# A change to a kernel

A Trainium2 kernel in raw Bass. Each change is traced through the code before it is run; then its result is given, and at the end why.

## The inputs

From the reference program:

~~~python
D_MODEL = 1024
BATCH = 1
SEQ = 1024
DEPTH = 2
HEAD_DIM = 64
ROPE_THETA = 10000.0
RMS_EPS = 1e-6
MIX_HALF = D_MODEL // 2
A_HEADS = MIX_HALF // HEAD_DIM
A_KV_HEADS = 2
IDX_HEADS = 8
IDX_DIM = 64
DSA_TOPK = 256
Q_BLOCK = 128
B_HEAD_DIM = 128
B_HEADS = MIX_HALF // B_HEAD_DIM
B_CHUNK = 64
C_WIDTH = MIX_HALF
C_BLOCKS = 8
C_BLOCK_W = C_WIDTH // C_BLOCKS
CONV_WIDTH = 4
RG_C = 8.0
D_HEADS = MIX_HALF // HEAD_DIM
D_KV_HEADS = 2
WINDOW = 128
MLP_HIDDEN = 4 * D_MODEL
N_EVEN = (DEPTH + 1) // 2
N_ODD = DEPTH // 2
EVEN_SPLITS = (A_HEADS * HEAD_DIM, A_KV_HEADS * HEAD_DIM, A_KV_HEADS * HEAD_DIM,
               IDX_HEADS * IDX_DIM, IDX_DIM, IDX_HEADS,
               MIX_HALF, MIX_HALF, MIX_HALF, MIX_HALF)
ODD_SPLITS = (C_WIDTH, C_WIDTH, D_HEADS * HEAD_DIM, D_KV_HEADS * HEAD_DIM, D_KV_HEADS * HEAD_DIM)
kernel_name = 'hybrid_dsa_hgrn2_rglru_swa_trunk'
~~~

The reference program's inputs, by name, type and shape:

~~~text
x: float32 [1, 1024, 1024]
positions: int32 [1, 1024]
norm_mix_g: float32 [2, 1024]
norm_mlp_g: float32 [2, 1024]
even_w_in: float32 [1, 1024, 3400]
even_w_out: float32 [1, 1024, 1024]
a_q_norm_g: float32 [1, 64]
a_k_norm_g: float32 [1, 64]
b_lb_logits: float32 [2, 512]
b_out_norm_g: float32 [1, 128]
odd_w_in: float32 [1, 1024, 1792]
odd_w_out: float32 [1, 1024, 1024]
c_conv_w: float32 [1, 4, 512]
c_conv_b: float32 [1, 512]
c_rgate_w: float32 [1, 8, 64, 64]
c_rgate_b: float32 [1, 512]
c_igate_w: float32 [1, 8, 64, 64]
c_igate_b: float32 [1, 512]
c_lambda: float32 [1, 512]
d_q_norm_g: float32 [1, 64]
d_k_norm_g: float32 [1, 64]
d_sinks: float32 [1, 8]
mlp_w_up: float32 [2, 1024, 4096]
mlp_w_down: float32 [2, 4096, 1024]
~~~

## The kernel

This version passes the check below. Parts that the changes do not touch are left out, as marked.

~~~python
from contextlib import ExitStack
import math
import numpy as np
import concourse.bass as bass
from concourse import mybir
ALU = mybir.AluOpType
ACT = mybir.ActivationFunctionType
AX_X = mybir.AxisListType.X
F32 = mybir.dt.float32
F32R = mybir.dt.float32r
BF16 = mybir.dt.bfloat16
F16 = mybir.dt.float16
# ... lines 13 to 16 left out
P = 128
S = 1024
D = 1024
T = S // P
KC = D // P
HT = S // 2
HID = 4 * D
HD = 64
# ... lines 25 to 27 left out
BIG = 1e30
MLP_GROUP = 4
MLP_ITERS = HID // P // MLP_GROUP
S_UNITS, S_SUMS, S_ITERS = 4 + 7, 4 * 7, MLP_ITERS - 1
# ... lines 32 to 36 left out
R_GMIX, R_GMLP, R_CONVB, R_RB, R_IB, R_LAM, R_CONVW, R_LB, R_GB, R_AQ, R_AK, R_DQ, R_DK = (
    0, 16, 32, 36, 40, 44, 48, 64, 72, 73, 74, 75, 76)
N_ROWS = 77
# ... lines 40 to 49 left out
    def link(self, instruction):
        self.wait(self.mark(instruction))
def build(nc, a, inv_freq, out):
    with ExitStack() as ctx:
        base = (nc.sbuf_base + 31) // 32 * 32
        KB = 1024
        def at(name, off, shape, dt=F32):
            return nc.alloc_sbuf_tensor_at(name, shape, dt, offset=base + off)
        def sem(name):
            return ctx.enter_context(nc.semaphore(name))
        R_H, R_WH, R_WL, R_RAW, R_X, R_U, R_C = 0, 64 * KB, 96 * KB, 128 * KB, 136 * KB, 168 * KB, 200 * KB
        M1, M2 = R_WH + 16 * KB, R_WL + 16 * KB
        h_hi = at("h_hi", R_H, [P, KC, S], F32R)
        h_lo = at("h_lo", R_H + 32 * KB, [P, KC, S], F32R)
        w_hi = at("w_hi", R_WH, [P, 8, 1024], F32R)
        w_lo = at("w_lo", R_WL, [P, 8, 1024], F32R)
        w_raw = at("w_raw", R_RAW, [P, 2, 1024])
        x = at("x_res", R_X, [P, T, D])
        u_hi = at("u_hi", R_U, [P, MLP_GROUP, S], F32R)
        u_lo = at("u_lo", R_U + 16 * KB, [P, MLP_GROUP, S], F32R)
# ... lines 70 to 84 left out
        ident, head_ones, rot = const("ident", 128), const("head_ones", 128), const("rot", 128)
        lmask = at("lmask", co[0], [P, 7, P], I8)
        cbias = const("cbias", 256)
        cT = const("cT", N_ROWS)
# ... lines 89 to 92 left out
        lb, oml = const("lb", 4), const("oml", 4)
# ... lines 94 to 96 left out
        mx, es = const("mx", 32), const("es", 24)
# ... lines 98 to 105 left out
        SCOFF = [0, 128]
        for q in range(2, T + 1):
            SCOFF.append(SCOFF[-1] + q * P)
        score = at("score", R_X, [P, SCOFF[T]])
# ... lines 110 to 119 left out
        tkc, tkb, cnt, kth, sfl, thr, need, keep = (
# ... lines 121 to 132 stand in the diff
        t2 = at("t2", M2 + 8 * KB, [P, 2, HT])
# ... lines 134 to 143 left out
        QS0 = at("QS0", R_H + 24 * KB, [P, 2, 2, 512], F32R)
        PH0 = at("PH0", R_H + 48 * KB, [P, 3, 512], F32R)
        PF0, PL0 = ([at(f"{n}0_{i}", R_H + (54 + 2 * i) * KB, [P, 512], dt) for i in range(3)]
# ... lines 147 to 162 stand in the diff
        klT = at("klT", R_U + 12 * KB, [P, 512])
        St = at("St", R_U + 14 * KB, [P, 512])
        ek = at("ek", R_C, [P, 512])
        qe = at("qe", R_C + 2 * KB, [P, 512])
# ... lines 167 to 188 left out
        ps = ctx.enter_context(nc.psum_tensor("ps", [P, 8, 512], F32))
        signs = at("signs", R_X, [P, 1024], I8)
        scr_v = nc.dram_tensor("scr_v", (P, T, 512), F32, kind="Internal").ap()
        scr_g = nc.dram_tensor("scr_g", (P, 4, S), F32, kind="Internal").ap()
# ... lines 193 to 214 left out
        U_OUT0 = len(MIX0)
# ... lines 216 to 221 left out
        def slot_of(n):
            if n < U_OUT0:
                return n % 4
            if n < U_MLP0:
                return n - U_OUT0
            if n < U_MIX1:
                return LAST_SLOTS[n - U_MIX1] if n >= U_MIX1 - 8 else None
            if n < U_OUT1:
                return (n - U_MIX1) % 4
            if n < U_MLP1:
                return (n - U_OUT1) % 4
            return LAST_SLOTS[n - U_ALL] if n >= U_ALL - 8 else None
# ... lines 234 to 260 left out
        w_hi_ready, w_ready = sem("w_hi_ready"), sem("w_ready")
        x_landed = [sem(f"x_landed{t}") for t in range(T)]
        own_act, own_dve, own_pool = sem("own_act"), sem("own_dve"), sem("own_pool")
# ... lines 264 to 276 stand in the diff
        iq_moved = [sem("iq_moved0"), sem("iq_moved1")]
        sg_saved = [sem("sg_saved0"), sem("sg_saved1")]
        att = {n: sem(n) for n in (
            "k_hi", "k_lo", "v_hi", "v_lo", "blanks", "q_turned", "q_scaled", "q_hi", "q_lo",
            "mx_done", "mx_read", "m_ready", "diag_ready", "st_done", "p_hi", "p_lo", "pv_done",
            "o_copied", "o_norm", "o_hi", "o_lo")}
        sink_arg, sink_exp, x_saved = (sem(n) for n in ("sink_arg", "sink_exp", "x_saved"))
        z_turned, z_inverted, z_spread = (sem(n) for n in ("z_turned", "z_inverted", "z_spread"))
        rq_spread, forget_ready = sem("rq_spread"), sem("forget_ready")
        q_copied = [[sem(f"q_copied{l}_{i}") for i in range(n)] for l, n in enumerate((2, 3))]
        hg = {n: sem("hg_" + n) for n in (
            "diff", "exp", "prod", "att", "att_read", "kl_arg", "kl_exp", "kl", "kl_turned", "klT", "qe_exp", "qe",
            "last_exp", "o", "o_sq", "o_ss", "o_sd", "o_norm", "o_turned", "o_full", "o_hi", "o_lo", "s_done",
            "s_ready")}
        chunk_moved = [sem(f"chunk_moved{i}") for i in range(4)]
# ... lines 292 to 298 stand in the diff
        HG_SLOTS = 7 * T + R_LOW + 1
# ... lines 300 to 305 stand in the diff
            return t.rearrange("p (h c) -> p h c", h=4)
        H_MIX0 = 0
# ... lines 308 to 314 stand in the diff
        ROPE1 = [(k, j, hf) for k, j, _ in MIX1 if k in ("dq", "dk") for hf in range(2)]
        def rope_index(layer, kind, j, hf):
            return ROPE0.index((kind, j, hf)) if layer == 0 else len(ROPE0) + ROPE1.index((kind, j, hf))
        def sq_index(layer, kind, j, hf):
            order = [r for r in (ROPE0, ROPE1)[layer] if r[0] in ("aq", "ak", "dq", "dk")]
            return 10 * layer + order.index((kind, j, hf))
        def unit_used(n):
# ... lines 322 to 328 stand in the diff
            if n < U_OUT1:
# ... lines 330 to 369 left out
        OC_FIRST, OC_SUMS, OC_TILES = 8, 16, (4, 5, 6, 7, 0, 1, 2, 3)
# ... lines 371 to 406 left out
        def block_outputs(layer, q, g=None):
# ... lines 408 to 517 left out
        def _(pool):
# ... lines 519 to 526 left out
            def split_high(n, extra=None):
                pool.wait_ge(raw_landed[n % 2], landed[n])
                for used in last_uses(n):
                    pool.wait_ge(*used)
                if extra is not None:
                    pool.wait_ge(*extra)
                k = slot_of(n)
                g.tensor_scalar(w_hi[:, k, :], w_raw[:, n % 2, :], 1.0, None, ALU.mult).then_inc(w_hi_ready, 1)
            def split_low(n):
                k = slot_of(n)
                pool.wait_ge(w_hi_ready, n + 1)
                g.tensor_tensor(w_lo[:, k, :], w_raw[:, n % 2, :], w_hi[:, k, :].bitcast(F32),
                                ALU.subtract).then_inc(w_ready, 1)
# ... lines 540 to 597 left out
            def spread_scales(layer, q):
# ... lines 599 to 603 left out
                g.tensor_scalar(rqb[layer][:, q % 2, :].rearrange("p (h c) -> p h c", c=HD),
                                rq[:, 8 * q:8 * q + 8].unsqueeze(2).to_broadcast((P, 8, HD)),
                                1.0, None, ALU.mult).then_inc(rq_spread, 1)
# ... lines 607 to 616 stand in the diff
# ... lines 617 to 624 left out
            def attention(layer, PF, PH, PL, diag):
                Z = EARLIER[layer]
                def diagonal(u):
# ... lines 628 to 633 left out
# ... lines 634 to 642 stand in the diff
# ... lines 643 to 648 left out
                    if u is not None and u % 2:
                        q = u // 2
                        dst = block_outputs(layer, q)
                        pool.wait_ge(att["o_hi"], Z["o_hi"] + q + 1)
                        g.tensor_tensor(h_lo[dst], o_den[dst], h_hi[dst].bitcast(F32), ALU.subtract) \
                            .then_inc(att["o_lo"], 1)
# ... lines 655 to 697 stand in the diff
# ... lines 698 to 708 left out
            pool.wait_ge(v_turned, N_VALUES)
            attention(1, PF1, PH1, PL1, diag1)
            split_mlp(1)
# ... lines 712 to 719 stand in the diff
        def _(act):
            own = Count(act, own_act)
            s = nc.scalar
            def norm(phase):
                def high(t):
                    for b in range(2):
# ... lines 726 to 738 stand in the diff
                    act.wait_ge(*x_ready(phase, t))
                    own.link(s.activation(h_lo[:, :, t * P:(t + 1) * P], x[:, t, :].rearrange("p (k c) -> p k c", k=KC),
# ... lines 741 to 963 left out
            def round_weights(n):
                if n in (4, U_MIX1 + 4):
                    act.wait_ge(w_ready, n)
                act.wait_ge(raw_landed[n % 2], landed[n])
                for used in last_uses(n):
                    act.wait_ge(*used)
                s.activation(w_hi[:, slot_of(n), :], w_raw[:, n % 2, :], ACT.Copy).then_inc(w_hi_ready, 1)
# ... lines 971 to 1017 left out
            for kind, j, _ in MIX0[11:]:
# ... lines 1019 to 1022 left out
                for hf in range(2):
# ... lines 1024 to 1026 left out
                    if kind == "bi":
# ... lines 1028 to 1032 left out
                        s.activation(tmpB[:, 1, :], ps[:, 5, :], ACT.Copy).then_inc(v_ready, 1)
                        nv += 1
                        nb += 1
                        act.wait_ge(v_ready, nv)
# ... lines 1037 to 1045 stand in the diff
                        if j >= 1:
                            act.wait_ge(sg_saved[hf], 16 * j)
                        s.activation(tmpB[:, hf, :], src, ACT.Silu).then_inc(proj_free, 1)
# ... lines 1049 to 1057 left out
            act.wait_ge(proj_free, H_MLP0)
            attention(0, qT, QS0, kT, KS0, va, VH0, PF0, PH0)
# ... lines 1060 to 1071 stand in the diff
                    tk, B = slice(c * P, (c + 1) * P), 1 << l
                    e = cl[:, n % RING, :].rearrange("p (b j) -> p b j", j=2 * B)
# ... lines 1074 to 1076 left out
                    if l == L_KL_EXP:
                        act.wait_ge(hg["kl_arg"], c + 1)
                        s.activation(ek[:], ek[:], ACT.Exp, scale=-1.0).then_inc(hg["kl_exp"], 1)
# ... lines 1080 to 1090 stand in the diff
                            act.wait_ge(hg["s_done"], c)
                        s.activation(klT[:], ps[:, 4, :], ACT.Copy).then_inc(hg["klT"], 1)
# ... lines 1093 to 1102 left out
                        .then_inc(hg["o_sd"], 1)
# ... lines 1104 to 1113 stand in the diff
            act.wait_ge(down_done, G_OUT1)
# ... lines 1115 to 1175 left out
        def _(dve):
# ... lines 1177 to 1190 left out
            def norm_low(phase, t):
                for b in range(2):
                    dve.wait_ge(n_hi, 16 * phase + 2 * t + b + 1)
# ... lines 1194 to 1221 stand in the diff
            dve.wait_ge(gain_landed, 16)
# ... lines 1223 to 1386 left out
            for n in range(LEVELS):
# ... lines 1388 to 1415 left out
                else:
                    link(v.tensor_scalar(need[:, lg], tkc[:, lg], -1.0, -0.5, ALU.mult, ALU.add))
                    for q in LONG:
# ... lines 1419 to 1421 left out
                        part = slice(SCOFF[q], SCOFF[q] + (q + 1) * P)
                        link(v.scalar_tensor_tensor(out=low_keys[q][:], in0=halves(score[:, part], I16, 1), scalar=need[:, i:i + 1],
# ... lines 1424 to 1432 stand in the diff
            link(v.tensor_tensor(thr[:, 0:NB], tkb[:, 0:NB], sfl[:, 0:NB], ALU.mult))
            v.memset(need[:], 0.0).then_inc(thr_ready, 1)
            dve.wait_ge(thr_ready, 1)
            def choose_keys(q, part):
# ... lines 1437 to 1449 left out
                if part == 3:
                    link(v.scalar_tensor_tensor(out=blk, in0=blk, scalar=thr[:, i:i + 1], in1=eq,
# ... lines 1452 to 1458 stand in the diff
                    dve.wait_ge(att["q_hi"], Z["q_hi"] + 2 * q + 2)
# ... lines 1460 to 1575 left out
            attention(0, qT, QS0, QL0, kT, KS0, va, VH0, VL0, identb0, nearb0)
            dve.wait_ge(b_ready, 8)
# ... lines 1578 to 1599 stand in the diff
                    dve.wait_ge(hg["last_exp"], d + 1)
                    dve.wait_ge(hg["o"], d + 1)
                    for h in range(4):
                        hs = slice(h * P, (h + 1) * P)
# ... lines 1604 to 1613 left out
                    v.tensor_reduce(ss[:, 0:4], heads(ps[:, 7, :]), AX_X, ALU.add).then_inc(hg["o_ss"], 1)
                d = after_chunk(n, R_NORM)
# ... lines 1616 to 1636 stand in the diff
                    if l == 0:
# ... lines 1638 to 1643 left out
                        if c == 0:
                            dve.wait_ge(masks_ready, 7)
                    i = 8 * c + l + 1
                    dve.wait_ge(hg["att"], i + 1)
# ... lines 1648 to 1654 stand in the diff
                    dve.wait_ge(u_hi_ready, 7 * i + (u0 + (2, 1, 3)[k]))
                    o = S_OPERAND[k]
                    v.tensor_tensor(uo_lo[o][:], source, uo_hi[o][:].bitcast(F32), ALU.subtract).then_inc(u_ready, 1)
# ... lines 1658 to 1756 left out
            add_and_norm(3, G_OUT1 + 16)
            mlp_by_halves(1)
# ... lines 1759 to 1765 stand in the diff
            def turn(phase, t):
                bufs = XN[phase]
                buf = bufs[t % len(bufs)]
                pe.wait_ge(n_xn, 8 * phase + t + 1)
                for b in range(2):
# ... lines 1771 to 1777 stand in the diff
                (ah, al), (bh, bl) = lhs, rhs
                t_.matmul(out_, ah, bh, start=first, stop=False)
                t_.matmul(out_, ah, bl, start=False, stop=False)
                return t_.matmul(out_, al, bh, start=False, stop=last)
            def project(p, slot, hf, between=None):
                for k in range(KC):
                    if between is not None:
                        between(k)
                    ws, hs = slice(k * P, (k + 1) * P), slice(hf * HT, (hf + 1) * HT)
# ... lines 1787 to 1789 left out
            def project_unit_half(p, n, hf, between=None):
                if hf == 0:
                    pe.wait_ge(w_ready, n + 1)
# ... lines 1793 to 1814 stand in the diff
                pe.wait_ge(w_ready, n0 + 8)
                pe.wait_ge(x_added, g0)
                pe.wait_ge(att["o_copied"], 4 * T)
                for t in range(T + 2):
                    if t < T:
# ... lines 1820 to 1826 stand in the diff
                h0, g0, n0, u0, _, _ = mlp_base(layer)
                with pe.Fori(0, S_ITERS) as i:
# ... lines 1829 to 1853 left out
            def down_last(layer, turns=None):
                _, g0, n0, u0, _, _ = mlp_base(layer)
                g1, n1, u1 = g0 + S_SUMS * S_ITERS, n0 + S_UNITS * S_ITERS, u0 + 7 * S_ITERS
                pe.wait_ge(w_ready, n1 + 8)
                pe.wait_ge(u_ready, u1 + 7)
# ... lines 1859 to 1865 stand in the diff
                r = rope_index(layer, kind, j, hf)
                pe.wait_ge(proj_free, p + 1)
# ... lines 1868 to 2071 left out
            for n in range(HG_SLOTS):
                c, l = divmod(n, 7)
                if c < T:
                    tk = slice(c * P, (c + 1) * P)
                    for i in ([8 * c] if l == 0 else []) + [8 * c + l + 1]:
# ... lines 2077 to 2094 stand in the diff
                        ins.then_inc(hg["kl_turned"], 1)
                d = after_chunk(n, R_OUT)
                if d is not None:
                    pe.wait_ge(hg["att_read"], 8 * (d + 1))
                    pe.wait_ge(hg["qe"], d + 1)
# ... lines 2100 to 2127 stand in the diff
            pe.wait_ge(proj_free, H_MIX1)
# ... lines 2129 to 2191 left out
~~~

## The check

Each version is built for the chip and then run in the instruction-level simulator with its race detector on. The run must end, and the outputs must be finite and agree with the reference within bounds. A version can fail by a data race, a semaphore race, a deadlock, NaN or inf, wrong values, a read of memory that it has not written, or a refusal by the build. The simulator fills memory that was never written with NaN and refuses most reads of bytes that still belong to an earlier tile.

## Change 1, to the kernel above

~~~diff
--- before.py
+++ after.py
@@ -121,12 +121,13 @@
             small(n, 8, I32 if n == "keep" else F32) for n in ("tkc", "tkb", "cnt", "kth", "sfl", "thr", "need", "keep"))
         qT = at("qT", R_U, [P, 4, S])
         iqT = at("iqT", R_U + 16 * KB, [P, 4, S])
-        kf = at("kf", R_U + 16 * KB, [P, 4, S])
+        KQ = (M2 - M1) // 4
+        kq = at("kq", M1, [P, 2 * (KQ + HD)])
+        kf, qf = (kq[:, o:o + T * 512].rearrange("p (c f) -> p c f", c=T) for o in (0, KQ))
         cosT = at("cosT", M1, [P, S])
         sinT = at("sinT", M1 + 4 * KB, [P, S])
         rl = at("rl", M1 + 8 * KB, [P, 2, HT])
-        bT = at("bT", M1, [P, 4, S])
-        qf = at("qf", M2, [P, 4, S])
+        bT = at("bT", R_U + 16 * KB, [P, 4, S])
         vtmp = at("vtmp", M2 + 12 * KB, [P, HT])
         xg = at("xg", M2, [P, 2, HT])
         sq = at("sq", M2 + 4 * KB, [P, 2, HT])
@@ -147,16 +148,12 @@
                     for n, dt in (("PF", F32), ("PL", F32R)))
         o_sum, o_den = at("o_sum", R_H, [P, KC, S]), at("o_den", R_H + 32 * KB, [P, KC, S])
         QL0 = at("QL0", R_U, [P, 4, S], F32R)
-        rqb = [at("rqb0", M1 + 12 * KB, [P, 2, 512]), at("rqb1", R_X + 28 * KB, [P, 2, 512])]
+        rqb = [at("rqb0", R_U + 16 * KB, [P, 2, 512]), at("rqb1", R_X + 28 * KB, [P, 2, 512])]
         VH0, VL0 = (at(n, R_X + o * KB, [P, T, 3, HD], F32R) for n, o in (("VH0", 18), ("VL0", 24)))
         diag0 = at("diag0", R_H + 60 * KB, [P, 3, 512], BF16)
         identb0 = at("identb0", R_X + 30 * KB, [P, P + 2], BF16)
         nearb0 = at("nearb0", R_X, [P, 2 * P], BF16)
         chosen = {q: at(f"chosen{q}", R_X + 4 * SCOFF[q - 1], [P, (q + 1) * P], BF16) for q in range(2, T)}
-        vB = at("vB", R_X, [P, T, 512])
-        sbg = at("sbg", R_X + 16 * KB, [P, 4, S])
-        qh = at("qh", R_H + 16 * KB, [P, 4, S])
-        bh = at("bh", R_H + 48 * KB, [P, 4, S])
         RING = 4
         cl = at("cl", R_U, [P, RING, 512])
         acc = at("acc", R_U + 8 * KB, [P, 2, 512])
@@ -264,13 +261,13 @@
         (const_landed, cs_saved, cs_landed, consts_built, tables_arg, tables_ready, ct_turned, ct_ready, small_arg,
          small_exp, n_sd, n_xn, n_turned, n_hi, n_lo, proj_done, proj_free, down_done, x_added, u_hi_ready, u_squared, u_ready,
          rot_done, rot_read, rope_done, sq_used, sdq_ready, sdk_ready, rq_ready, iw_turned, iw_ready, ik_copied,
-         v_turned, v_ready, sc_done, sc_read, sc_added, thr_ready, level_ready, level_counted, signs_back, gain_landed, vb_saved, lf_ready, b_ready, vb_landed, sg_landed, keys_chosen,
+         v_turned, v_ready, sc_done, sc_read, sc_added, thr_ready, level_ready, level_counted, signs_back, gain_landed, vb_saved, lf_ready, b_ready, keys_chosen,
          masks_ready, gw_zero, gw_landed, conv_done, gate_done, gate_read, a_ready, frac_ready, root_ready, oc_ready,
          oc_hi, oc_lo, out_saved) = (sem(n) for n in (
              "const_landed cs_saved cs_landed consts_built tables_arg tables_ready ct_turned ct_ready small_arg "
              "small_exp n_sd n_xn n_turned n_hi n_lo proj_done proj_free down_done x_added u_hi_ready u_squared u_ready "
              "rot_done rot_read rope_done sq_used sdq_ready sdk_ready rq_ready iw_turned iw_ready ik_copied "
-             "v_turned v_ready sc_done sc_read sc_added thr_ready level_ready level_counted signs_back gain_landed vb_saved lf_ready b_ready vb_landed sg_landed keys_chosen "
+             "v_turned v_ready sc_done sc_read sc_added thr_ready level_ready level_counted signs_back gain_landed vb_saved lf_ready b_ready keys_chosen "
              "masks_ready gw_zero gw_landed conv_done gate_done gate_read a_ready frac_ready root_ready oc_ready "
              "oc_hi oc_lo out_saved").split())
         ik_hi, ik_lo, iq_hi, iq_lo = (sem(n) for n in ("ik_hi", "ik_lo", "iq_hi", "iq_lo"))
@@ -292,7 +289,7 @@
         block = ctx.enter_context(nc.Block())
         N_CONST_DMAS = 16
         N_VALUES = 2 * (1 + 4 + 1)
-        L_KL_ARG, L_KL_EXP, L_KL_PROD, L_KL_TURN, L_KL_COPY = 0, 2, 3, 3, 6
+        L_KL_ARG, L_KL_EXP, L_KL_PROD, L_KL_TURN, L_KL_COPY = 0, 2, 3, 4, 6
         L_QE_EXP, L_QE_PROD, L_LAST, L_SPLIT = 4, 5, 6, 6
         R_OUT, R_SQUARE, R_STATE, R_ROOT, R_NORM, R_TURN, R_GATE, R_HIGH, R_LOW = 1, 4, 5, 6, 7, 6, 9, 10, 11
         READ_LAG = 3
@@ -300,6 +297,16 @@
         def after_chunk(n, r):
             c, rem = divmod(n - r - 7, 7)
             return c if rem == 0 and 0 <= c < T else None
+        def chunk_values(t, c):
+            return t[:, 4:8, c * P:(c + 1) * P]
+        def of_chunk(t, c):
+            return t[:, c, :].rearrange("p (h c) -> p h c", h=4)
+        def by_chunks(t, j, hf):
+            return t[:, 4 * hf:4 * hf + 4, j * P:(j + 1) * P]
+        def in_chunks(ap):
+            return ap.rearrange("p (c t) -> p c t", c=4)
+        OA_SLOTS = [7 * c + l for c in range(2, T) for l in (0, 2)] + [7 * T + l for l in (0, 2, 4, 5)]
+        OA_LAG = 3
         def chunk_landed(c):
             return chunk_moved[min(c, 2) + c // 4], 32 * (1, 1, 2, 4)[min(c, 2) + c // 4]
         def heads(t):
@@ -308,7 +315,7 @@
         H_MLP0 = 2 * len(MIX0)
         H_MIX1 = H_MLP0 + 2 * MLP_GROUP * MLP_ITERS
         H_MLP1 = H_MIX1 + 2 * len(MIX1)
-        G_OUT0, G_MLP0 = 0, 16
+        G_OUT0, G_MLP0 = 0, 32
         G_OUT1 = G_MLP0 + MLP_SUMS
         G_MLP1 = G_OUT1 + 32
         ROPE0 = [(k, j, hf) for k, j, _ in MIX0 if k in ("iq", "ik", "aq", "ak") for hf in range(2)]
@@ -322,7 +329,7 @@
             if n < U_OUT0:
                 return proj_done, 2 * n + 2
             if n < U_MLP0:
-                return down_done, G_OUT0 + 16
+                return down_done, G_OUT0 + (16 if n < U_OUT0 + 4 else 32)
             if n < U_MIX1:
                 j = n - (U_MIX1 - 8)
                 return (proj_done, H_MLP0 + 8 * S_ITERS + 2 * j + 2) if j < 4 else (down_done, G_OUT1)
@@ -607,10 +614,11 @@
             def forget(j, hf):
                 tk = slice(hf * HT, (hf + 1) * HT)
                 pool.wait_ge(proj_free, 2 * (15 + j) + hf + 1)
-                if j == 3 and hf == 0:
+                if j == 0 and hf == 0:
                     pool.wait_ge(att["q_turned"], T)
-                own.link(g.tensor_scalar(bT[:, j, tk], kf[:, j, tk], oml[:, j:j + 1], lb[:, j:j + 1], ALU.mult, ALU.add))
-                g.tensor_scalar(kf[:, j, tk], bT[:, j, tk], -1.0, 1.0, ALU.mult, ALU.add).then_inc(forget_ready, 1)
+                k, f = by_chunks(kf, j, hf), in_chunks(bT[:, j, tk])
+                own.link(g.tensor_scalar(f, k, oml[:, j:j + 1], lb[:, j:j + 1], ALU.mult, ALU.add))
+                g.tensor_scalar(k, f, -1.0, 1.0, ALU.mult, ALU.add).then_inc(forget_ready, 1)
             for n in range(U_OUT0 + 4):
                 if 4 <= n < U_OUT0:
                     split_low(n)
@@ -634,9 +642,23 @@
                     for h in range(4):
                         ins = g.tensor_scalar(diag[:, u % 3, h * P:(h + 1) * P], ident[:], m[:, h:h + 1], None, ALU.mult)
                     ins.then_inc(att["diag_ready"], 1)
+                def level_mask(l):
+                    if l == 0:
+                        pool.wait_ge(att["mx_read"], 1)
+                    B = 1 << l
+                    v = lmask[:, l, :].rearrange("p (b j) -> p b j", j=2 * B)
+                    own.link(g.memset(lmask[:, l, :], 1.0))
+                    own.link(g.memset(v[:, :, 0:B], 0.0))
+                    own.link(g.affine_select(out=v, in_=v, compare_op=ALU.is_ge, fill=0.0, base=B - 1,
+                                             pattern=[[2 * B, P // (2 * B)], [0, 2 * B]], channel_multiplier=-1))
+                    g.affine_select(out=v, in_=v, compare_op=ALU.is_ge, fill=0.0, base=0,
+                                    pattern=[[-2 * B, P // (2 * B)], [0, 2 * B]],
+                                    channel_multiplier=1).then_inc(masks_ready, 1)
                 for u in range(2):
                     diagonal(u)
                 for n in range(STEPS[layer]):
+                    if layer == 0 and n % 4 == 2 and n // 4 < 7:
+                        level_mask(n // 4)
                     if n < len(TILES[layer]):
                         pool.wait_ge(att["p_hi"], Z["p_hi"] + n + 1)
                         g.tensor_tensor(PL[n % 3][:], PF[n % 3][:], PH[:, n % 3, :].bitcast(F32), ALU.subtract) \
@@ -655,43 +677,23 @@
                     if layer == 1 and oc_unit(n) is not None:
                         split_low(oc_unit(n))
             attention(0, PF0, PH0, PL0, diag0)
-            pool.wait_ge(keys_chosen, T - 2)
-            for l in range(7):
-                B = 1 << l
-                v = lmask[:, l, :].rearrange("p (b j) -> p b j", j=2 * B)
-                own.link(g.memset(lmask[:, l, :], 1.0))
-                own.link(g.memset(v[:, :, 0:B], 0.0))
-                own.link(g.affine_select(out=v, in_=v, compare_op=ALU.is_ge, fill=0.0, base=B - 1,
-                                         pattern=[[2 * B, P // (2 * B)], [0, 2 * B]], channel_multiplier=-1))
-                g.affine_select(out=v, in_=v, compare_op=ALU.is_ge, fill=0.0, base=0,
-                                pattern=[[-2 * B, P // (2 * B)], [0, 2 * B]],
-                                channel_multiplier=1).then_inc(masks_ready, 1)
             for n in range(7 * T):
                 c, l = divmod(n, 7)
                 tk, B = slice(c * P, (c + 1) * P), 1 << l
-                e = cl[:, n % RING, :].rearrange("p (h b j) -> p h b j", h=4, j=2 * B)
-                keys = kf[:, :, tk].rearrange("p h (b j) -> p h b j", j=2 * B)
-                queries = qh[:, :, tk].rearrange("p h (b j) -> p h b j", j=2 * B)
+                e = cl[:, n % RING, :].rearrange("p (m s j) -> p m s j", s=2, j=B)
+                pairs = kq[:, 0:2 * (KQ + B)].rearrange("p (s r) -> p s r", s=2)[:, :, c * 512:(c + 1) * 512]
+                mixed = pairs.rearrange("p s (m j) -> p m s j", j=2 * B)[:, :, :, 0:B]
                 pool.wait_ge(hg["exp"], 2 * n + 2)
-                g.tensor_tensor(e[:, :, :, 0:B], e[:, :, :, 0:B], keys[:, :, :, 0:B], ALU.mult) \
-                    .then_inc(hg["prod"], 1)
-                g.tensor_tensor(e[:, :, :, B:2 * B], e[:, :, :, B:2 * B], queries[:, :, :, B:2 * B], ALU.mult) \
-                    .then_inc(hg["prod"], 1)
+                g.tensor_tensor(e, e, mixed, ALU.mult).then_inc(hg["prod"], 1)
                 if l == L_KL_PROD:
                     pool.wait_ge(hg["kl_exp"], c + 1)
-                    g.tensor_tensor(heads(ek[:]), heads(ek[:]), kf[:, :, tk], ALU.mult).then_inc(hg["kl"], 1)
+                    g.tensor_tensor(ek[:], ek[:], kf[:, c, :], ALU.mult).then_inc(hg["kl"], 1)
                 if l == L_QE_PROD:
                     pool.wait_ge(hg["qe_exp"], c + 1)
-                    g.tensor_tensor(heads(qe[:]), heads(qe[:]), qh[:, :, tk], ALU.mult).then_inc(hg["qe"], 1)
-                if l == L_SPLIT:
-                    unit = U_OUT0 + 4 + c // 2
-                    if c == 0:
-                        for c_ in range(T):
-                            pool.wait_ge(*chunk_landed(c_))
-                    if c % 2 == 0:
-                        split_high(unit)
-                    else:
-                        split_low(unit)
+                    g.tensor_tensor(qe[:], qe[:], qf[:, c, :], ALU.mult).then_inc(hg["qe"], 1)
+                if l == L_SPLIT and c >= 2 and c % 2:
+                    split_low(U_OUT0 + 4 + c // 2 - 1)
+            split_low(U_OUT0 + 7)
             pool.wait_ge(hg["att_read"], 8 * T)
             window_and_causal_masks().then_inc(consts_built, 1)
             split_mlp(0)
@@ -712,8 +714,12 @@
         def x_ready(phase, t):
             if phase == 0:
                 return x_landed[t], 16
-            g0 = {1: G_OUT0, 2: G_MLP0 + S_SUMS * S_ITERS, 3: G_OUT1 + 16}[phase]
+            g0 = {1: G_OUT0 + 16, 2: G_MLP0 + S_SUMS * S_ITERS, 3: G_OUT1 + 16}[phase]
             return x_added, g0 + 2 * t + 2
+        def first_bank(phase):
+            return 0 if phase == 1 else 4
+        def turned_bank(phase, t, b):
+            return 4 - first_bank(phase) + (2 * t + b) % 4
         GAIN = [R_GMIX, R_GMLP, R_GMIX + 8, R_GMLP + 8]
         XN = [[xn, xn2], [xn, xn2], [xn], [xn, xn2]]
         @block.scalar
@@ -726,13 +732,13 @@
                         act.wait_ge(n_turned, phase * 16 + 2 * t + b + 1)
                         if phase == 0:
                             s.activation(h_hi[:, 4 * b:4 * b + 4, t * P:(t + 1) * P],
-                                         ps[:, (2 * t + b) % 4, :].rearrange("p (k c) -> p k c", k=4), ACT.Copy) \
+                                         ps[:, turned_bank(phase, t, b), :].rearrange("p (k c) -> p k c", k=4), ACT.Copy) \
                                 .then_inc(n_hi, 1)
                             continue
                         for k in range(4):
                             kc = 4 * b + k
                             ins = s.activation(h_hi[:, kc, t * P:(t + 1) * P],
-                                               ps[:, (2 * t + b) % 4, k * P:(k + 1) * P], ACT.Identity,
+                                               ps[:, turned_bank(phase, t, b), k * P:(k + 1) * P], ACT.Identity,
                                                scale=cT[:, GAIN[phase] + kc:GAIN[phase] + kc + 1])
                         ins.then_inc(n_hi, 1)
                 for t in range(T):
@@ -1037,9 +1043,9 @@
                         act.dma_start(scr_v[:, 4 * hf:4 * hf + 4, j * P:(j + 1) * P],
                                       tmpB[:, 1, :].rearrange("p (t c) -> p t c", t=4)).then_inc(vb_saved, 16)
                     if kind == "bq":
-                        s.activation(qf[:, j, tk], src, ACT.Silu).then_inc(proj_free, 1)
+                        s.activation(by_chunks(qf, j, hf), in_chunks(src), ACT.Silu).then_inc(proj_free, 1)
                     if kind == "bf":
-                        s.activation(kf[:, j, tk], src, ACT.Sigmoid).then_inc(proj_free, 1)
+                        s.activation(by_chunks(kf, j, hf), in_chunks(src), ACT.Sigmoid).then_inc(proj_free, 1)
                     if kind == "bg":
                         if j == 0 and hf == 0:
                             act.wait_ge(vb_saved, 16 * nb)
@@ -1060,12 +1066,17 @@
             act.wait_ge(att["o_lo"], T)
             act.wait_ge(b_ready, 8)
             for c in range(T):
-                tk = slice(c * P, (c + 1) * P)
-                act.dma_start(bh[:, :, tk], bT[:, :, tk]).then_inc(chunk_landed(c)[0], 16)
-                act.dma_start(qh[:, :, tk], qf[:, :, tk]).then_inc(chunk_landed(c)[0], 16)
-                if c == 1:
-                    act.dma_start(vB[:], scr_v).then_inc(vb_landed, 16)
-                    act.dma_start(sbg[:], scr_g).then_inc(sg_landed, 16)
+                act.dma_start(chunk_values(o_sum, c), heads(scr_v[:, c, :])).then_inc(chunk_landed(c)[0], 16)
+                act.dma_start(chunk_values(o_den, c), scr_g[:, :, c * P:(c + 1) * P]).then_inc(chunk_landed(c)[0], 16)
+            for t in range(T):
+                act.dma_start(x[:, t, :], a["x"][0, t * P:(t + 1) * P, :]).then_inc(x_landed[t], 16)
+            def round_last(i):
+                c = 2 * i + 1
+                act.wait_ge(hg["prod"], 7 * c + 7)
+                act.wait_ge(hg["kl"], c + 1)
+                act.wait_ge(hg["qe"], c + 1)
+                act.wait_ge(hg["att"], 8 * c + 1)
+                round_weights(U_OUT0 + 4 + i)
             for n in range(HG_SLOTS):
                 c, l = divmod(n, 7)
                 if c < T:
@@ -1080,11 +1091,11 @@
                     if l == L_QE_EXP:
                         if c:
                             act.wait_ge(hg["o"], c)
-                        s.activation(heads(qe[:]), bh[:, :, tk], ACT.Exp).then_inc(hg["qe_exp"], 1)
+                        s.activation(heads(qe[:]), bT[:, :, tk], ACT.Exp).then_inc(hg["qe_exp"], 1)
                     if l == L_LAST:
                         if c:
                             act.wait_ge(hg["s_ready"], c)
-                        s.activation(es[:, 0:4], bh[:, :, c * P + P - 1], ACT.Exp).then_inc(hg["last_exp"], 1)
+                        s.activation(es[:, 0:4], bT[:, :, c * P + P - 1], ACT.Exp).then_inc(hg["last_exp"], 1)
                     if l == L_KL_COPY:
                         act.wait_ge(hg["kl_turned"], c + 1)
                         if c:
@@ -1104,10 +1115,9 @@
                 d = after_chunk(n, R_HIGH)
                 if d is not None:
                     act.wait_ge(hg["o_full"], d + 1)
-                    s.activation(h_hi[:, 4:8, d * P:(d + 1) * P], heads(vB[:, d, :]), ACT.Copy).then_inc(hg["o_hi"], 1)
-            act.wait_ge(hg["o_lo"], T)
-            for t in range(T):
-                act.dma_start(x[:, t, :], a["x"][0, t * P:(t + 1) * P, :]).then_inc(x_landed[t], 16)
+                    s.activation(h_hi[:, 4:8, d * P:(d + 1) * P], chunk_values(o_den, d), ACT.Copy).then_inc(hg["o_hi"], 1)
+                if l == L_SPLIT and c >= 2 and c % 2 == 0:
+                    round_last(c // 2 - 1 if c < T else 3)
             norm(1)
             mlp(0)
             norm(2)
@@ -1194,28 +1204,26 @@
                     if phase == 0:
                         dst = slice(t * P, (t + 1) * P)
                         v.tensor_tensor(h_lo[:, 4 * b:4 * b + 4, dst],
-                                        ps[:, (2 * t + b) % 4, :].rearrange("p (k c) -> p k c", k=4),
+                                        ps[:, turned_bank(phase, t, b), :].rearrange("p (k c) -> p k c", k=4),
                                         h_hi[:, 4 * b:4 * b + 4, dst].bitcast(F32), ALU.subtract).then_inc(n_lo, 1)
                         continue
                     for k in range(4):
                         kc = 4 * b + k
                         dst = slice(t * P, (t + 1) * P)
                         ins = v.scalar_tensor_tensor(
-                            out=h_lo[:, kc, dst], in0=ps[:, (2 * t + b) % 4, k * P:(k + 1) * P],
+                            out=h_lo[:, kc, dst], in0=ps[:, turned_bank(phase, t, b), k * P:(k + 1) * P],
                             scalar=cT[:, GAIN[phase] + kc:GAIN[phase] + kc + 1],
                             in1=h_hi[:, kc, dst].bitcast(F32), op0=ALU.mult, op1=ALU.subtract)
                     ins.then_inc(n_lo, 1)
-            def add_bank(g, i, t, hf, first_x=None):
-                dve.wait_ge(down_done, i + (g + 1))
-                if first_x is not None:
-                    dve.wait_ge(*first_x)
+            def add_bank(g, t, hf, bank0=4):
+                dve.wait_ge(down_done, g + 1)
                 dst = x[:, t, hf * HT:(hf + 1) * HT]
-                v.tensor_tensor(dst, ps[:, 4 + g % 4, :], dst, ALU.add).then_inc(x_added, 1)
-            def add_and_norm(phase, g0, first_x=False):
+                v.tensor_tensor(dst, ps[:, bank0 + g % 4, :], dst, ALU.add).then_inc(x_added, 1)
+            def add_and_norm(phase, g0):
                 for t in range(T + 1):
                     if t < T:
                         for hf in range(2):
-                            add_bank(g0 + 2 * t + hf, 0, t, hf, (x_landed[t], 32) if first_x else None)
+                            add_bank(g0 + 2 * t + hf, t, hf, first_bank(phase))
                         norm_tile(phase, t)
                     if t >= 1:
                         norm_low(phase, t - 1)
@@ -1424,9 +1432,6 @@
                                                     in1=halves(score[:, part], U16, 0), op0=ALU.is_equal, op1=ALU.mult))
                     v.memset(tkc[:, lg], 0.5 - 2.0 ** (LOW_BITS - 1)).then_inc(level_ready, 1)
                     dve.wait_ge(level_ready, n + 2)
-            link(v.tensor_copy(score[:, 0:P], cbias[:, P:2 * P]))
-            link(v.memset(score[:, P:2 * P], 0.0))
-            link(v.tensor_copy(score[:, 2 * P:3 * P], cbias[:, P:2 * P]))
             link(v.tensor_copy(halves(tkb[:, lg], I16, 1), need[:, lg]))
             link(v.tensor_scalar(halves(tkb[:, lg], U16, 0), tkc[:, lg], -1.0, 0.5, ALU.mult, ALU.add))
             own.wait(taken_short)
@@ -1452,7 +1457,7 @@
                                                 op0=ALU.is_gt, op1=ALU.add))
                     link(v.tensor_scalar(chosen[q][:], blk, BIG, -BIG, ALU.mult, ALU.add))
                     diag = chosen[q][:, q * P:(q + 1) * P]
-                    v.tensor_tensor(diag, diag, cbias[:, P:2 * P], ALU.add).then_inc(keys_chosen, 1)
+                    v.tensor_tensor(diag, diag, nearb0[:, P:2 * P], ALU.add).then_inc(keys_chosen, 1)
             def attention(layer, Q, QS, QL, K, KS, V, VH, VL, identb, nearb):
                 Z, NQ, N = EARLIER[layer], N_QUERY_BUFS[layer], len(TILES[layer])
                 def query_low(q):
@@ -1578,22 +1583,26 @@
             dve.wait_ge(att["o_lo"], T)
             for n in range(HG_SLOTS):
                 c, l = divmod(n, 7)
+                if n - OA_LAG in OA_SLOTS:
+                    i = OA_SLOTS.index(n - OA_LAG)
+                    dve.wait_ge(x_landed[i // 2], 32)
+                    dve.wait_ge(down_done, G_OUT0 + i + 1)
+                    part = x[:, i // 2, i % 2 * HT:(i % 2 + 1) * HT]
+                    v.tensor_tensor(part, ps[:, 4, :], part, ALU.add).then_inc(x_added, 1)
                 if c < T:
                     tk, B = slice(c * P, (c + 1) * P), 1 << l
                     if n >= RING:
                         cc, ll = divmod(n - RING, 7)
                         dve.wait_ge(hg["att"], 8 * cc + ll + 2)
-                    if l == 0:
-                        dve.wait_ge(*chunk_landed(c))
-                    bb = bh[:, :, tk].rearrange("p h (b j) -> p h b j", j=2 * B)
+                    bb = bT[:, :, tk].rearrange("p h (b j) -> p h b j", j=2 * B)
                     ref = bb[:, :, :, B - 1:B].to_broadcast((P, 4, P // (2 * B), 2 * B))
                     v.tensor_tensor(cl[:, n % RING, :].rearrange("p (h b j) -> p h b j", h=4, j=2 * B), bb, ref,
                                     ALU.subtract).then_inc(hg["diff"], 1)
                     if l == L_KL_ARG:
                         if c:
                             dve.wait_ge(hg["kl_turned"], c)
-                        last = bh[:, :, c * P + P - 1:c * P + P].to_broadcast((P, 4, P))
-                        v.tensor_tensor(heads(ek[:]), bh[:, :, tk], last, ALU.subtract).then_inc(hg["kl_arg"], 1)
+                        last = bT[:, :, c * P + P - 1:c * P + P].to_broadcast((P, 4, P))
+                        v.tensor_tensor(heads(ek[:]), bT[:, :, tk], last, ALU.subtract).then_inc(hg["kl_arg"], 1)
                 d = after_chunk(n, R_STATE)
                 if d is not None:
                     dve.wait_ge(hg["s_done"], d + 1)
@@ -1616,21 +1625,21 @@
                 if d is not None:
                     dve.wait_ge(hg["o_sd"], d + 1)
                     link(v.reciprocal(rstd[:, 0:4], sd[:, 0:4]))
-                    v.tensor_tensor(heads(vB[:, d, :]), heads(ps[:, 5, :]),
+                    v.tensor_tensor(chunk_values(o_sum, d), heads(ps[:, 5, :]),
                                     rstd[:, 0:4].unsqueeze(2).to_broadcast((P, 4, P)), ALU.mult) \
                         .then_inc(hg["o_norm"], 1)
                 d = after_chunk(n, R_GATE)
                 if d is not None:
                     dve.wait_ge(hg["o_turned"], d + 1)
-                    dve.wait_ge(sg_landed, 16)
-                    v.scalar_tensor_tensor(out=heads(vB[:, d, :]), in0=heads(ps[:, 7, :]), scalar=cT[:, R_GB:R_GB + 1],
-                                           in1=sbg[:, :, d * P:(d + 1) * P], op0=ALU.mult, op1=ALU.mult) \
+                    dve.wait_ge(*chunk_landed(d))
+                    v.scalar_tensor_tensor(out=chunk_values(o_den, d), in0=heads(ps[:, 7, :]), scalar=cT[:, R_GB:R_GB + 1],
+                                           in1=chunk_values(o_den, d), op0=ALU.mult, op1=ALU.mult) \
                         .then_inc(hg["o_full"], 1)
                 d = after_chunk(n, R_LOW)
                 if d is not None:
                     dk = slice(d * P, (d + 1) * P)
                     dve.wait_ge(hg["o_hi"], d + 1)
-                    v.tensor_tensor(h_lo[:, 4:8, dk], heads(vB[:, d, :]), h_hi[:, 4:8, dk].bitcast(F32), ALU.subtract) \
+                    v.tensor_tensor(h_lo[:, 4:8, dk], chunk_values(o_den, d), h_hi[:, 4:8, dk].bitcast(F32), ALU.subtract) \
                         .then_inc(hg["o_lo"], 1)
                 c, l = divmod(n - READ_LAG, 7)
                 if 0 <= c < T:
@@ -1648,7 +1657,7 @@
                     dve.wait_ge(hg["att_read"], i)
                     v.copy_predicated(heads(acc[:, c % 2, :]), lmask[:, l, :].unsqueeze(1).to_broadcast((P, 4, P)),
                                       heads(ps[:, i % 4, :])).then_inc(hg["att_read"], 1)
-            add_and_norm(1, G_OUT0, first_x=True)
+            add_and_norm(1, G_OUT0 + 16)
             def mlp_by_halves(layer):
                 h0, g0, n0, u0, q0, _ = mlp_base(layer)
                 def low(i, k, source):
@@ -1759,7 +1768,7 @@
             mlp_last(1)
             for t in range(T):
                 for hf in range(2):
-                    add_bank(G_MLP1 + S_SUMS * S_ITERS + 2 * t + hf, 0, t, hf)
+                    add_bank(G_MLP1 + S_SUMS * S_ITERS + 2 * t + hf, t, hf)
         @block.tensor
         def _(pe):
             t_ = nc.tensor
@@ -1771,7 +1780,7 @@
                     if t >= 2:
                         pe.wait_ge(n_lo, 16 * phase + 2 * (t - 2) + b + 1)
                     for k in range(4):
-                        ins = t_.transpose(ps[:, (2 * t + b) % 4, k * P:(k + 1) * P],
+                        ins = t_.transpose(ps[:, turned_bank(phase, t, b), k * P:(k + 1) * P],
                                            buf[:, (4 * b + k) * P:(4 * b + k + 1) * P], ident[:])
                     ins.then_inc(n_turned, 1)
             def products(out_, lhs, rhs, first, last):
@@ -1793,22 +1802,28 @@
                 if p >= 4:
                     pe.wait_ge(proj_free, p - 3)
                 project(p, slot_of(n), hf, between)
-            def down(src, slots, g, i16, t, w_last=None, k0=0):
+            def down(src, slots, g, t, w_last=None, k0=0, bank0=4):
                 for hf in range(2):
                     if g + hf >= 4:
-                        pe.wait_ge(x_added, i16 + (g + hf - 3))
+                        pe.wait_ge(x_added, g + hf - 3)
                     ts_, cs = slice(t * P, (t + 1) * P), slice(hf * HT, (hf + 1) * HT)
                     for k, slot in enumerate(slots):
                         if w_last is not None and k == len(slots) - 1:
                             pe.wait_ge(w_ready, w_last)
-                        ins = products(ps[:, 4 + (g + hf) % 4, :], (src[0][:, k0 + k, ts_], src[1][:, k0 + k, ts_]),
+                        ins = products(ps[:, bank0 + (g + hf) % 4, :], (src[0][:, k0 + k, ts_], src[1][:, k0 + k, ts_]),
                                        (w_hi[:, slot, cs], w_lo[:, slot, cs]), k == 0, k == len(slots) - 1)
                     ins.then_inc(down_done, 1)
-            def out_projection(phase, n0, g0):
+            def out_projection_of_recurrence(phase, n0, g0):
                 pe.wait_ge(w_ready, n0 + 7)
+                pe.wait_ge(hg["att_read"], 8 * T)
                 for t in range(T + 2):
                     if t < T:
-                        down((h_hi, h_lo), list(range(8)), g0 + 2 * t, 0, t, n0 + 8 if t == 0 else None)
+                        pe.wait_ge(hg["o_lo"], t + 1)
+                        down((h_hi, h_lo), list(range(4, 8)), g0 + 2 * t, t, n0 + 8 if t == 0 else None, k0=4,
+                             bank0=first_bank(phase))
+                    if t == 2:
+                        pe.wait_ge(x_added, g0)
+                        pe.wait_ge(hg["o_full"], T)
                     if t >= 2:
                         turn(phase, t - 2)
             def out_projection_of_attention(phase, n0, g0):
@@ -1820,7 +1835,7 @@
                         pe.wait_ge(att["o_lo"], T + t + 1)
                         if t == 1:
                             pe.wait_ge(att["o_norm"], 2 * T)
-                        down((h_hi, h_lo), list(range(4)), g0 + 2 * t, 0, t, k0=4)
+                        down((h_hi, h_lo), list(range(4)), g0 + 2 * t, t, k0=4)
                     if t >= 2:
                         turn(phase, t - 2)
             def mlp_by_halves(layer):
@@ -1859,7 +1874,7 @@
                 for t in range(T):
                     if t == T // 2:
                         pe.wait_ge(u_ready, u1 + 8)
-                    down((u_hi, u_lo), [slot_of(n1 + 4 + j) for j in range(4)], g1 + 2 * t, 0, t)
+                    down((u_hi, u_lo), [slot_of(n1 + 4 + j) for j in range(4)], g1 + 2 * t, t)
                     if turns is not None and t >= 2:
                         turn(turns, t - 2)
             def rope_products(layer, kind, j, hf, p):
@@ -2077,18 +2092,21 @@
                         if i >= 4:
                             pe.wait_ge(hg["att_read"], i - 3)
                         if i % 8:
-                            pe.wait_ge(hg["prod"], 2 * n + 2)
+                            pe.wait_ge(hg["prod"], n + 1)
                         else:
-                            pe.wait_ge(*chunk_landed(c))
+                            pe.wait_ge(forget_ready, 8)
                         for h in range(4):
                             hs = slice(h * P, (h + 1) * P)
-                            keys, queries = (cl[:, n % RING, hs],) * 2 if i % 8 else (kf[:, h, tk], qh[:, h, tk])
+                            keys, queries = (cl[:, n % RING, hs],) * 2 if i % 8 else (kf[:, c, hs], qf[:, c, hs])
                             ins = t_.matmul(ps[:, i % 4, hs], keys, queries, start=True, stop=True)
                         ins.then_inc(hg["att"], 1)
                     if l == L_KL_TURN:
                         pe.wait_ge(hg["kl"], c + 1)
                         if c:
                             pe.wait_ge(hg["klT"], c)
+                        added = sum(m < n for m in OA_SLOTS)
+                        if added:
+                            pe.wait_ge(x_added, G_OUT0 + added)
                         for h in range(4):
                             hs = slice(h * P, (h + 1) * P)
                             ins = t_.transpose(ps[:, 4, hs], ek[:, hs], ident[:])
@@ -2100,28 +2118,37 @@
                     if d:
                         pe.wait_ge(hg["s_ready"], d)
                         pe.wait_ge(hg["o_norm"], d)
-                    else:
-                        pe.wait_ge(vb_landed, 16)
+                    pe.wait_ge(*chunk_landed(d))
                     for h in range(4):
                         hs = slice(h * P, (h + 1) * P)
-                        ins = t_.matmul(ps[:, 5, hs], acc[:, d % 2, hs], vB[:, d, hs], start=True, stop=(d == 0))
+                        ins = t_.matmul(ps[:, 5, hs], acc[:, d % 2, hs], chunk_values(o_sum, d)[:, h, :], start=True, stop=(d == 0))
                         if d:
                             ins = t_.matmul(ps[:, 5, hs], qe[:, hs], St[:, hs], start=False, stop=True)
                     ins.then_inc(hg["o"], 1)
                     pe.wait_ge(hg["klT"], d + 1)
                     for h in range(4):
                         hs = slice(h * P, (h + 1) * P)
-                        ins = t_.matmul(ps[:, 6, hs], klT[:, hs], vB[:, d, hs], start=True, stop=True)
+                        ins = t_.matmul(ps[:, 6, hs], klT[:, hs], chunk_values(o_sum, d)[:, h, :], start=True, stop=True)
                     ins.then_inc(hg["s_done"], 1)
                 d = after_chunk(n, R_TURN)
                 if d is not None:
                     pe.wait_ge(hg["o_norm"], d + 1)
                     for h in range(4):
                         hs = slice(h * P, (h + 1) * P)
-                        ins = t_.transpose(ps[:, 7, hs], vB[:, d, hs], ident[:])
+                        ins = t_.transpose(ps[:, 7, hs], chunk_values(o_sum, d)[:, h, :], ident[:])
                     ins.then_inc(hg["o_turned"], 1)
-            pe.wait_ge(hg["o_lo"], T)
-            out_projection(1, U_OUT0, G_OUT0)
+                if n in OA_SLOTS:
+                    i = OA_SLOTS.index(n)
+                    ts_, cs = slice(i // 2 * P, (i // 2 + 1) * P), slice(i % 2 * HT, (i % 2 + 1) * HT)
+                    if i == 0:
+                        pe.wait_ge(w_ready, U_OUT0 + 4)
+                    pe.wait_ge(x_added, G_OUT0 + i)
+                    pe.wait_ge(hg["klT"], min(c, T))
+                    for k in range(4):
+                        ins = products(ps[:, 4, :], (h_hi[:, k, ts_], h_lo[:, k, ts_]), (w_hi[:, k, cs], w_lo[:, k, cs]),
+                                       k == 0, k == 3)
+                    ins.then_inc(down_done, 1)
+            out_projection_of_recurrence(1, U_OUT0, G_OUT0 + 16)
             pe.wait_ge(n_lo, 32)
             mlp_by_halves(0)
             up_last(0)
~~~

### Trace

1. The diff, hunk by hunk.
- Layout: `kq` at M1, shape [P, 2*(KQ+HD)]; `kf`, `qf` become views of it; `bT` moves to R_U+16K; `rqb0` moves to R_U+16K; `vB`, `sbg`, `qh`, `bh` removed.
- Semaphores `vb_landed`, `sg_landed` removed; L_KL_TURN 3 to 4; helpers, `OA_SLOTS`, `OA_LAG`.
- G_MLP0 16 to 32; `unit_used` split in two.
- Pool: `forget` by chunks, its `q_turned` wait moved to j=0; `level_mask` moved inside attention; one product per slot on `hg["prod"]`; `split_high` of the last four units leaves Pool.
- `x_ready`, `first_bank`, `turned_bank`.
- ACT: chunked Silu/Sigmoid; values and gates DMA'd into `o_sum`/`o_den` columns 4:8; `x` reload moved ahead of the HG loop; `round_last`.
- DVE: `add_bank`; three `score` writes removed; `nearb0` replaces `cbias`; adds from bank 4; normalised output into `o_sum`, gated output into `o_den`.
- PE: `down` with `bank0`; early projection in bank 4; `out_projection_of_recurrence`.

2. Bytes of `kq`. M1 = 80K, M2 = 112K, KQ = 32K/4 = 8192. `kq` holds 16512 floats = 66048 B, from 80K to 144.5K. It is an aliased name, so no new allocation. `kf` covers 80–96K and `qf` covers 112–128K. These are `w_hi` and `w_lo` slots 4–7. `qf` keeps its old address.

3. The `mixed` operand. `pairs` splits 2(KQ+B) elements in two, so the s step is KQ+B. The step is 8193 for l=0 and 8256 for l=6, both under the 32768 limit of the step field and under the row of 16512. Part s=0 reads `kf` at c*512+m*2B+j, the first half of each block. Part s=1 reads offset KQ+B+c*512+m*2B+j, the second half of the same block in `qf`. For c=7, B=64 the highest index is 8256+3584+384+63 = 12287, the last element of `qf`. `e` has shape [P, 512/2B, 2, B], the same as `mixed`. The count on `prod` is now one per slot, and PE waits `n + 1`. In `round_last` the wait is 7c+7. Both agree.

4. Does `kf` at M1 collide with its neighbours? It overlaps `cosT`, `sinT` and `rl` (80–92K) and `iqS0` (92–96K), the latter at the old place of `rqb0`, which has moved away. ACT writes `by_chunks(kf, j, hf)` during the "bf" units. The last rope reads of those tables and their waits are left out.

5. `bT` and `rqb0` share bytes. `rqb0` is 184–188K, which is `bT[:, 0, :]`. `forget(0, 0)` waits `att["q_turned"] >= T` before writing `bT`. The readers of `rqb0` and the call order of `forget` and `spread_scales` are left out. `bT` also aliases `iqT`, as the old `kf` did, and is written later than it was. In the HG loop, `cl` through `St` occupy 168–184K, clear of `bT`.

6. Value and gate DMAs. `chunk_values(o_sum, c)` is 16–32K and `chunk_values(o_den, c)` is 48–64K, the bytes the old `qh` and `bh` used. They follow `act.wait_ge(att["o_lo"], T)`. There are still two DMAs per chunk:
- c=0: semaphore 0, value 32.
- c=1: semaphore 1, value 32.
- c=2,3: semaphore 2, value 64.
- c=4..7: semaphore 3, value 128.
Each wait is the full total. PE waits `chunk_landed(d)` before bank 5 and DVE waits it before the gate.

7. Earlier reload of `x`. R_X holds `score`, `chosen`, `VH0`, `VL0`, `identb0` and `nearb0`. The DMAs are issued after the `att["o_lo"] >= T` wait, which stands at the end of attention 0. `vB` and `sbg` no longer live there. DVE waits `x_landed[i // 2] >= 32` before each add.

8. Bank 4 by hand. `OA_SLOTS` = 14, 16, 21, 23, …, 49, 51, 56, 58, 60, 61, which is 16 entries.
- n=14 (c=2): PE waits `klT >= 2`, so ACT's copy of chunk 1 from slot 13 is finished. It writes bank 4 and `down_done` becomes 1. DVE adds at n=17.
- n=16: PE waits `x_added >= 1`. DVE's slot 17 add stands first in its slot. DVE's slot 16 needs `att` up to slot 13, already issued.
- n=18: the transposes wait `x_added >= 2`, given at the top of DVE slot 19. DVE slot 18 waits `att` of slots 14 and 15, and ACT's `o_hi >= 1`.
- n=20: ACT copies after `kl_turned >= 3`. At n=21 PE waits `klT >= 3`.
- Tail: HG_SLOTS = 68, so the adds at 59, 61, 63 and 64 lie inside the loop. PE at 61 waits `x_added >= 15` from DVE slot 63. DVE needs `s_done` (PE 57) there, and its own slot 63 add precedes `o_norm`. PE slot 62 then turns d=7 after `o_norm >= 8`, later in DVE slot 63. No cycle forms.

9. Chunk buffer reuse for d. PE reads the values at R_OUT. DVE overwrites them at R_NORM, after `s_done >= d+1` at R_STATE. PE transposes after `o_norm`. The gate is written in place in `o_den` after `o_turned`. ACT writes `h_hi[:, 4:8, dk]`, the `o_sum` bytes, after `o_full`, so after the transpose. DVE subtracts in place after `o_hi`. Each link has its wait.

10. `round_last(i)` overwrites slot 4+i, that is `kf` chunks 2i and 2i+1. It runs at n = 20, 34, 48 and 62 (c=8, l=6), and it waits `prod`, `kl`, `qe` and `att >= 8c+1` for c=2i+1. Those cover Pool's and PE's reads of `kf` and `qf`. `split_low` writes the `qf` bytes at n = 27, 41, 55 and after the loop, behind `w_hi_ready >= n+1`. The removed `chunk_landed` waits guarded copies that no longer exist. `last_uses` of these units is left out.

11. Second projection. With g0 = 16, `down` writes banks 0–3 after `att_read >= 8T` and `o_lo >= t+1`. For g=16, 17 it waits `x_added >= 13, 14`; those banks are free of adds until then. DVE reads `bank0 + g % 4` with `first_bank(1) = 0`, which matches. Turns use banks 4–7 and start at t=2 after `x_added >= 16` (bank 4), `o_full >= T` (banks 5, 7) and, through DVE's earlier slots, the state read of bank 6. `x_ready(1, t)` = 16+2t+2 matches the add count. Other phases give `4 - 4 + …`, the old banks.

12. Masks and removed lines. `level_mask` needs STEPS[0] > 26 to raise `masks_ready` to 7; STEPS is left out. The removed wait `keys_chosen >= T-2` is replaced by `mx_read >= 1` together with the switch from `cbias` to `nearb0`. The writer of `nearb0` is left out. `nearb0` is R_X bytes 0–512, and the three removed writes covered `score[:, 0:384]`. Whether anything still reads them is not printed. PE's `forget_ready >= 8` matches 4×2 calls, and DVE keeps `b_ready >= 8` before reading `bT`.

13. Weighing. No printed line gives a certain fault: counts, banks and operand steps agree. The open points are all in omitted lines, among them `kf` over the rope tables, `rqb0` inside `bT`, and the writer of `nearb0`. If one fails, a data race is the likely form. The riskiest new access is ACT's `round_weights` overwriting `kf`, closed by `act.wait_ge(hg["prod"], 7 * c + 7)` and its three neighbours. The forecast is a pass, with moderate confidence.

Verdict before the run: it passes the check (chance of passing: 62 in 100).

### Result

The version passed the check. It also gave the right result on a Trainium2 chip.

## Why change 1 passed

A near version read memory that it had not written, or went out of bounds:

~~~text
RuntimeError: Attempt to read data for sbuf tensor kq_118 (id: 75) accessed memory that's potentially conflicting with
  - kf_116 (line 57, 
~~~

From that version to this one:

~~~diff
--- before.py
+++ after.py
@@ -122,7 +122,7 @@
         qT = at("qT", R_U, [P, 4, S])
         iqT = at("iqT", R_U + 16 * KB, [P, 4, S])
-        kf, qf = at("kf", M1, [P, T, 512]), at("qf", M2, [P, T, 512])
         KQ = (M2 - M1) // 4
         kq = at("kq", M1, [P, 2 * (KQ + HD)])
+        kf, qf = (kq[:, o:o + T * 512].rearrange("p (c f) -> p c f", c=T) for o in (0, KQ))
         cosT = at("cosT", M1, [P, S])
         sinT = at("sinT", M1 + 4 * KB, [P, S])
~~~

The change has Pool multiply against `mixed`, an operand cut from `kq[:, 0:2 * (KQ + B)]` that reaches the keys at M1 and the queries at M2 in one access pattern. The part most likely to break is the name under which those bytes are written. ACT writes them through `by_chunks(kf, j, hf)` and `by_chunks(qf, j, hf)`, and `forget` rewrites `kf`.

The line that keeps it right is `kf, qf = (kq[:, o:o + T * 512].rearrange(...) for o in (0, KQ))`. It makes both names views of `kq`, at offsets 0 and KQ = 8192, so every write of the keys and queries and the read through `mixed` belong to one tensor.

The near version declared `at("kf", M1, [P, T, 512])` and `at("qf", M2, [P, T, 512])` as tensors of their own. The addresses are the same, but the bytes were then written as `kf` and read as `kq`. The message names that pair: a read of `kq_118` conflicting with `kf_116`. The refused read is likely Pool's first `g.tensor_tensor(e, e, mixed, ALU.mult)`.

The rule comes from the check and the message: the simulator refuses most reads of bytes that still belong to another tensor. No chip run of the near version is shown; its addresses equal those of the version that gave the right result there.

The trace in hindsight. Steps 1 to 3 decided it: `kf` and `qf` are views of `kq`, and the s step KQ+B (8193 to 8256) ends at index 12287, the last element of `qf`. The trace noted the views but never asked under which name the bytes read through `mixed` are written, which is where the near version failed. It named `round_weights` as the riskiest access instead. The numbers hold on recount, but two phrases do not hold as written. Step 2's "no new allocation" is true of the bytes only: `kq` is declared through `at(...)` as a tensor of its own, which is the distinction the message reports. In step 8, DVE's wait on `s_done` for d=7 stands in slot 61 (R_STATE = 5), ahead of slot 63; the conclusion that no cycle forms is unchanged. Steps 4, 5, 10 and 12 rested on left-out lines, and step 7 on the unprinted attention code. The pass settles those doubts for the check: `kf` over the rope tables, `rqb0` inside `bT`, `last_uses`, STEPS[0] above 26, and the writer of `nearb0`.

To carry over. When a change adds a wide tensor over the bytes of two existing ones so that one instruction can read both, check that whatever last writes those bytes before the read writes through that tensor or a view of it. Most reads through one allocation of bytes last written through another at the same address are refused by the simulator.
